# A change to a kernel

A Trainium2 kernel in raw Bass. Each change is traced through the code before it is run; then its result is given, and at the end why.

## The inputs

From the reference program:

~~~python
D_MODEL = 1024
BATCH = 1
SEQ = 512
DEPTH = 2
N_A_LAYERS = DEPTH // 2
N_B_LAYERS = DEPTH - N_A_LAYERS
SSM_EXPAND = 2
D_INNER = SSM_EXPAND * D_MODEL
SSM_HEAD_DIM = 64
SSM_HEADS = D_INNER // SSM_HEAD_DIM
SSM_GROUPS = 4
SSM_STATE = 128
CONV_WIDTH = 4
CHUNK = 256
CONV_DIM = D_INNER + 2 * SSM_GROUPS * SSM_STATE
SSM_IN_DIM = D_INNER + CONV_DIM + SSM_HEADS
MLA_HEADS = 16
QK_NOPE = 64
QK_ROPE = 32
V_HEAD = 64
Q_LORA = 384
KV_LORA = 256
ROPE_BASE = 10000.0
Q_BLOCK = 128
MLA_IN_DIM = Q_LORA + MLA_HEADS * V_HEAD
EPS = 1e-6
DEPTH_2 = 1
CHUNK_2 = 128
A_WIDTH = D_MODEL
A_HEADS = 8
A_HEAD_DIM = A_WIDTH // A_HEADS
B_WIDTH = D_MODEL
B_GROUPS = 16
B_GROUP_DIM = B_WIDTH // B_GROUPS
CONV_WIDTH_2 = 3
D_FF = ((8 * D_MODEL // 3 + 127) // 128) * 128
N_IN = 2 * A_WIDTH + 3 * B_WIDTH + 2 * D_MODEL
_drawn_inputs = setup_inputs
def setup_inputs(seed=0):
    out = dict(first_inputs(seed))
    for name, value in second_inputs(seed + 1).items():
        if name != "x":
            out[name + "_2"] = value
    return out
def setup_inputs(seed=0):
    import zlib
    import numpy as np
    out = dict(_drawn_inputs(seed))
    spreads = {}
    factors = {'g_pre': 3.906,
     'ssm_conv_b': 4.161,
     'ssm_g_out': 6.064,
     'kv_g_in': 8.0,
     'kv_g_latent': 8.0,
     'mla_g_q': 8.0,
     'g_final': 82.313,
     'sgu_norm_2': 100.375,
     'sgu_b_2': 92.041,
     'ffn2_norm_2': 20.116,
     'ssm_D': 2.926,
     'ffn1_norm_2': 8.0,
     'mix_norm_2': 3.879,
     'conv_w_2': 3.138,
     'w_proj_b_2': 3.172}
    for name, (base, spread) in spreads.items():
        noise = np.random.default_rng([zlib.crc32(name.encode()), seed]).standard_normal(out[name].shape)
        drawn = base * np.exp(spread * noise) if base else spread * noise
        out[name] = __import__('jax').numpy.asarray(drawn.astype(out[name].dtype))
    for name, factor in factors.items():
        out[name] = (out[name] * factor).astype(out[name].dtype)
    return out
~~~

## The kernel

This version passes the check below. Parts that the changes do not touch are left out, as marked.

~~~python
from collections import defaultdict
from contextlib import ExitStack
import numpy as np
import concourse.bass as bass
from concourse import mybir
F32 = mybir.dt.float32
F32R = mybir.dt.float32r
BF16 = mybir.dt.bfloat16
I32 = mybir.dt.int32
ACT = mybir.ActivationFunctionType
ALU = mybir.AluOpType
AX = mybir.AxisListType
D = 1024
S = 512
KT = D // 128
EPS = 1e-6
FT = 22
NR = 4
NS = 3
AHEAD = NS - 1
N_CONST = 16
BIG = -3.0e38
SCALE = 96 ** -0.5
MAGIC = 12582912.0
PI = float(np.float32(np.pi)) - 2e-7
OFF = [0, 512, 896, 1152]
# ... lines 27 to 32 stand in the diff
        ("sgu_norm", 8), ("conv_w2", 24), ("ffn2_norm", 8), ("final_norm", 8), ("dt_bias", 1), ("A_log", 1),
        ("inv", 1), ("sign", 1)]
def vec_columns():
    at, out = 0, {}
    for name, n in VECS:
        out[name] = (at, n)
        at += n
    return out, at
# ... lines 41 to 62 stand in the diff
    seq += [("ssm_out_a", k) for k in range(8)]
    seq += [("ssm_out_b", n) for n in range(8)]
# ... lines 65 to 69 left out
    for f in ("ffn1", "ffn2"):
# ... lines 71 to 73 left out
        if f == "ffn1":
# ... lines 75 to 78 left out
            for j in range(8):
                seq += [("mix_in", 32 + j), ("proj_a", j), ("mix_in", 40 + j), ("proj_b", j)]
            seq += [("mix_out", n) for n in range(8)]
# ... lines 82 to 95 stand in the diff
        del gates[:]
        steps.append(("tile", n, mine, side))
        for what, m in mine:
            if what == "zgate" and m % 4 == 3:
                due.append((no + 1, ("gfold", m // 4)))
                due.append((no + 2, ("gsum", m // 4)))
# ... lines 102 to 116 stand in the diff
        if n < 16:
            steps.append(("zed", n))
# ... lines 119 to 145 stand in the diff
        steps.append(("y", q))
# ... lines 147 to 152 left out
def turn_pieces():
    rest, out = 2 * np.pi, []
    for _ in range(4):
# ... lines 156 to 171 left out
    def up(self):
        self.n += 1
        return self.h
class Waits:
    def __init__(self, engine):
        self.engine = engine
        self.met = {}
    def wait_ge(self, sem, value):
        if self.met.get(sem.name, 0) < value:
            self.met[sem.name] = value
            self.engine.wait_ge(sem, value)
class Banks:
    def __init__(self):
        self.bank, self.full, self.empty, self.before, self.top = {}, {}, {}, {}, {}
    def place(self, key, bank, full, empty):
        self.bank[key], self.full[key], self.empty[key] = bank, full, empty
        self.before[key] = self.top.get(bank)
        self.top[bank] = key
class Ring:
    def __init__(self, ids):
        self.ids, self.at = ids, 0
    def next(self):
        b = self.ids[self.at % len(self.ids)]
        self.at += 1
        return b
class Squares:
    def __init__(self):
        self.slot, self.square, self.folded, self.gone = {}, {}, {}, {}
        self.n, self.turn, self.last = 0, 0, [None, None]
    def add(self, key):
        self.n += 1
        self.square[key] = self.n
# ... lines 204 to 209 left out
    def fold(self, key):
        self.folded[key] = len(self.folded) + 1
# ... lines 212 to 214 left out
def build_in(nc, dr, out, top):
    def sem(name):
        return top.enter_context(nc.semaphore(name))
    def sb(name, shape, dt=F32, stack=top):
        return stack.enter_context(nc.sbuf_tensor(name, shape, dt))
    raw = [sb(f"raw{i}", [128, 1024]) for i in range(NR)]
    wr = [sb(f"wr{i}", [128, 1024], F32R) for i in range(NS)]
    wl = [sb(f"wl{i}", [128, 1024], F32R) for i in range(NS)]
    XR = sb("XR", [128, KT, S], F32R)
    XL = sb("XL", [128, KT, S], F32R)
    H = sb("H", [128, KT, S])
    SQ = [sb(f"SQ{i}", [128, S]) for i in range(2)]
    ACC = sb("ACC", [128, S])
    TB = sb("TB", [128, S])
    RS = sb("RS", [128, S])
    cols, nv = vec_columns()
    vec = sb("vec", [128, nv])
    ident = sb("ident", [128, 128])
    ones = sb("ones", [128, 128])
    identb = sb("identb", [128, 128], BF16)
    mneg = sb("mneg", [128, 128], BF16)
    SV, SS, RN, RQ, RT, RP, GV, GW, GN = [sb(n, [128, 4]) for n in ("SV", "SS", "RN", "RQ", "RT", "RP", "GV", "GW",
                                                                     "GN")]
    gain2 = sb("gain2", [128, KT])
    PB = [top.enter_context(nc.psum_tensor(f"pb{i}", [128, S], F32)) for i in range(8)]
# ... lines 240 to 245 stand in the diff
    before = sb("before", [128, 128], F32, ph2)
    U = [sb(f"U{i}", [128, S + 3], F32, ph2) for i in range(2)]
    CV = [sb(f"CV{i}", [128, S], F32, ph2) for i in range(2)]
    XD = sb("XD", [128, 4, 4, 128], F32, ph2)
    BC = sb("BC", [128, 2, S], F32, ph2)
    CB = [sb(f"CB{i}", [128, 1280], F32, ph2) for i in range(2)]
    LL = [sb(f"LL{i}", [128, 2, 1664], F32, ph2) for i in range(2)]
    CH = sb("CH", [64, S], F32R, ph2)
    HQ = sb("HQ", [128, 128], F32R, ph2)
    DT, T1, T2, T3, CM = [sb(n, [128, 128], F32, ph2) for n in ("DT", "T1", "T2", "T3", "CM")]
    DTT = sb("DTT", [128, 4, 32], F32, ph2)
    NCT = sb("NCT", [128, 4, 32], F32, ph2)
    CMT = sb("CMT", [128, 4, 32], F32, ph2)
    negA = sb("negA", [128, 1], F32, ph2)
    prior = sb("prior", [128, 1], F32, ph2)
# ... lines 261 to 281 left out
    ph = ExitStack()
# ... lines 283 to 288 left out
    VG = sb("VG", [128, 4, 1024], F32, ph2)
# ... lines 290 to 308 left out
    def col(name, i=0):
        at = cols[name][0] + i
# ... lines 311 to 316 stand in the diff
    s_res = sem("s_res")
# ... lines 318 to 327 stand in the diff
    s_dec, s_ll, s_mul, s_y, s_yn = sem("s_dec"), sem("s_ll"), sem("s_mul"), sem("s_y"), sem("s_yn")
    s_zed, s_zsilu, s_zg, s_ynorm = sem("s_zed"), sem("s_zsilu"), sem("s_zg"), sem("s_ynorm")
    s_yhi, s_ylo = sem("s_yhi"), sem("s_ylo")
    s_rotarg, s_sin, s_rot = sem("s_rotarg"), sem("s_sin"), sem("s_rot")
    s_craw, s_kr, s_krope, s_ckhi, s_cklo = [sem("s_" + n) for n in ("craw", "kr", "krope", "ckhi", "cklo")]
    s_cqhi, s_cqlo = sem("s_cqhi"), sem("s_cqlo")
    s_rk, s_tq, s_sg, s_sgs, s_v, s_vt = sem("s_rk"), sem("s_tq"), sem("s_sg"), sem("s_sgs"), sem("s_v"), sem("s_vt")
    s_qp, s_kp, s_qe, s_qt, s_kh = sem("s_qp"), sem("s_kp"), sem("s_qe"), sem("s_qt"), sem("s_kh")
# ... lines 336 to 338 left out
    s_hn, s_ga, s_gs, s_up, s_hg, s_hhi, s_hlo = [sem("s_" + n) for n in ("hn", "ga", "gs", "up", "hg", "hhi", "hlo")]
    s_vg, s_vsq, s_vgn, s_ug, s_ugg = [sem("s_" + n) for n in ("vg", "vsq", "vgn", "ug", "ugg")]
    s_mt, s_g1, s_gu, s_yahi, s_yalo = [sem("s_" + n) for n in ("mt", "g1", "gu", "yahi", "yalo")]
    s_c1, s_mid, s_cwx, s_ybhi, s_yblo = [sem("s_" + n) for n in ("c1", "mid", "cwx", "ybhi", "yblo")]
    s_e, s_es, s_proj, s_mg, s_mghi, s_mglo = [sem("s_" + n) for n in ("e", "es", "proj", "mg", "mghi", "mglo")]
    s_fin = sem("s_fin")
    seq = unit_order()
    unit = {name: i for i, name in enumerate(seq)}
    steps, last_gates, tail = ssm_steps()
    convs = [x[1] for x in steps if x[0] == "conv"]
    conv_no = {n: i for i, n in enumerate(convs)}
# ... lines 350 to 358 left out
    def whole(name, n):
# ... lines 360 to 368 stand in the diff
            for n in {"m1": ("m1", "m2"), "m2": ()}.get(s, (s,)):
# ... lines 370 to 375 left out
    bk = Banks()
# ... lines 377 to 389 stand in the diff
                    bk.place("spread x", 3, (s_spread, spreads["x"] + 1), (s_rs, 1))
# ... lines 391 to 401 left out
                    bk.place("sum " + s, 3, (s_sums, sums_no[s]), (s_sv, taken[s]))
# ... lines 403 to 408 stand in the diff
        elif what == "y":
# ... lines 410 to 415 left out
    ring = Ring([0, 1, 2])
# ... lines 417 to 421 left out
    ring = Ring([4, 5, 6, 0, 1])
# ... lines 423 to 438 left out
    ring = Ring([0, 1])
# ... lines 440 to 460 left out
    ring = Ring([0, 1, 2, 4, 5, 6])
# ... lines 462 to 464 left out
        ring = Ring([0, 1, 2, 4, 5, 6, 7])
# ... lines 466 to 490 left out
    ring, mring = Ring([0, 1, 2]), Ring([4, 5, 6, 7])
# ... lines 492 to 496 left out
    ring = Ring([0, 1, 2, 4, 5, 6, 7])
# ... lines 498 to 512 left out
    def width(j):
        return dr[seq[j][0]][seq[j][1]].shape[1]
    block = top.enter_context(nc.Block())
    @block.sync
    def _(e):
        w = Waits(e)
        for j in range(len(seq)):
            name, n = seq[j]
            if j >= NR:
# ... lines 522 to 528 stand in the diff
                w.wait_ge(s_xlo, tile_x(5, 7))
                w.wait_ge(s_sq, sq.square["mx", 7])
                e.dma_start(BB[:, :], dr["sgu_b"]).then_inc(s_bias, 16)
                e.dma_start(WS[:, :, :], dr["sgu_w"]).then_inc(s_ws, 16)
# ... lines 533 to 537 left out
    def _(e):
# ... lines 539 to 546 left out
        def opened(key):
            old = bk.before[key]
            if old is not None:
                w.wait_ge(*bk.empty[old])
            return PB[bk.bank[key]]
# ... lines 552 to 554 left out
            return e.matmul(o, l, xr, start=False, stop=last)
# ... lines 556 to 562 stand in the diff
            m.then_inc(s_sums, 1)
# ... lines 564 to 570 left out
        def tile_of(key, name, n, xr, xl, k=KT, ready=None, side=None):
# ... lines 572 to 579 stand in the diff
                m = three(o[:, :], r[:, c], l[:, c], xr[:, t, :], xl[:, t, :], t == 0, t == k - 1)
            m.then_inc(s_unit, 1)
        def ssm_side(what, *m):
            if what == "xsum":
                sums("x")
            elif what == "xscale":
# ... lines 586 to 591 stand in the diff
                o = opened("flip")
                w.wait_ge(s_dt, 1)
                w.wait_ge(s_cm, 1)
                e.transpose(o[:, 0:128], DT[:, :], ident[:, :])
                e.transpose(o[:, 128:256], CM[:, :], ident[:, :]).then_inc(s_flip, 1)
# ... lines 597 to 614 left out
        def decays(q):
            w.wait_ge(s_chh, 1)
            w.wait_ge(s_chl, 1)
            for h in (2 * q, 2 * q + 1):
# ... lines 619 to 624 stand in the diff
            w.wait_ge(s_mul, q + 1)
# ... lines 626 to 630 left out
            m.then_inc(s_y, 1)
# ... lines 632 to 639 stand in the diff
                    heads(n)
# ... lines 641 to 661 left out
        def latents():
# ... lines 663 to 673 left out
            def side(i):
                if i == 0:
                    spread("kv")
                if i == 2:
                    sums("ck")
                if i == 4:
                    spread("ck")
                if i == 8:
                    sums("cq")
# ... lines 683 to 689 stand in the diff
                    o = opened(("v", hf, i))
# ... lines 691 to 774 left out
        def ffn(f):
            name = f"ffn{f + 1}"
            def side(j):
                if f == 0 and j == 1:
                    sums("m1", 0, "m")
                    sums("m2", 4, "m")
                if f == 0 and j == READY[0]:
                    spread("both")
                if f == 0 and j == READY[0] + 2:
                    spread("first")
                if f == 1 and j == 0:
                    sums("f2")
                if f == 1 and j == READY[1]:
# ... lines 788 to 794 stand in the diff
                    r, l = take(name + "_out", 3 * c + n)
# ... lines 796 to 801 left out
        def second_mixer():
# ... lines 803 to 837 left out
            for j in range(8):
# ... lines 839 to 841 left out
                w.wait_ge(s_yblo, 8)
# ... lines 843 to 849 stand in the diff
        ffn(0)
# ... lines 851 to 855 left out
    def _(e):
# ... lines 857 to 859 left out
        def hi():
            j = n_hi[0]
            n_hi[0] += 1
            if j >= len(seq):
                return
            w.wait_ge(s_raw[j % NR], 16 * (j // NR + 1))
            if j >= NS:
                w.wait_ge(s_unit, j - NS + 1)
            e.activation(wr[j % NS][:, 0:width(j)], raw[j % NR][:, 0:width(j)], ACT.Copy).then_inc(s_hi, 1)
        def square(key, src, gain=1.0):
            i = sq.slot.get(key)
            if i is None:
                e.activation(accs[key[0]][:, :], src, ACT.Square, scale=gain).then_inc(s_sq, 1)
                return
            if sq.gone[key] is not None:
                w.wait_ge(*sq_gone(sq.gone[key]))
            e.activation(SQ[i][:, :], src, ACT.Square, scale=gain).then_inc(s_sq, 1)
# ... lines 877 to 881 left out
        def gate(what, n):
            if what == "cgate":
                i = conv_no[n]
                dst = YN[:, n - 16, :] if n < 32 else BC[:, (n - 32) // 4, :]
                w.wait_ge(s_conv, i + 1)
                if n >= 32 and n % 4:
                    w.wait_ge(s_mix, 4 * (n % 4))
                e.activation(dst, CV[i % 2][:, :], ACT.Silu).then_inc(s_silu, 1)
            elif what == "zgate":
                w.wait_ge(s_zg, n + 1)
                if n % 4 == 0 and n >= 8:
# ... lines 893 to 905 stand in the diff
                o = PB[bk.bank["decay", h]]
                w.wait_ge(*bk.full["decay", h])
                w.wait_ge(s_nct, 1)
                if q >= 2:
                    w.wait_ge(s_y, q - 1)
                for k in range(4):
                    m = e.activation(v[:, 512 * k:512 * k + 128], o[:, 128 * k:128 * k + 128], ACT.Relu,
# ... lines 913 to 921 left out
        def y_hi(t):
            w.wait_ge(s_ynorm, t + 1)
            e.activation(YR[:, t, :], YN[:, t, :], ACT.Copy).then_inc(s_yhi, 1)
        def after_residual(stage, n, session, st, gain):
            w.wait_ge(s_res, 8 * stage + n + 1)
            square((session, n), H[:, n, :])
            if gain is not None:
                x_hi(n, H[:, n, :], col(gain, n))
# ... lines 930 to 940 stand in the diff
                    e.activation(T1[:, :], T1[:, :], ACT.Exp, scale=-1.0).then_inc(s_dtexp, 1)
                elif what == "zed":
                    i = n % 2
                    w.wait_ge(s_zed, n + 1)
# ... lines 945 to 1066 left out
        def second_mixer():
            for hf in range(2):
                for k in range(4):
                    hi()
                for i in range(4):
                    part = VG[:, i, 512 * hf:512 * hf + 512]
# ... lines 1073 to 1092 left out
            for j in range(8):
# ... lines 1094 to 1100 left out
                e.activation(MG[:, 0, j, :], CW[j % 2][:, :], ACT.Copy).then_inc(s_mghi, 1)
            for n in range(8):
# ... lines 1103 to 1108 stand in the diff
        w.wait_ge(s_vec, 16)
# ... lines 1110 to 1119 stand in the diff
        attention()
# ... lines 1121 to 1124 left out
    def _(e):
# ... lines 1126 to 1128 left out
        def lo():
            j = n_lo[0]
# ... lines 1131 to 1136 stand in the diff
        def fold(*key):
            w.wait_ge(s_sq, sq.square[key])
            acc = accs[key[0]]
            if key[1] > 1:
                w.wait_ge(s_fold, sq.folded[key[0], key[1] - 1])
            i = sq.slot[key]
            e.tensor_tensor(acc[:, :], acc[:, :], SQ[i][:, :], ALU.add).then_inc(s_fold, 1)
# ... lines 1144 to 1167 left out
        def root(key, n=D):
# ... lines 1169 to 1172 left out
        def row_scale(key):
            b = bk.bank["spread " + key]
            w.wait_ge(*bk.full["spread " + key])
            e.tensor_copy(RS[:, :], PB[b][:, :]).then_inc(s_rs, 1)
        def sum_of(key, n):
            w.wait_ge(*bk.full["sum " + key])
            if key != "g0":
# ... lines 1180 to 1191 stand in the diff
            w.wait_ge(c.h, c.n)
            e.scalar_tensor_tensor(out=T1[:, :], in0=DT[:, :], scalar=-1.0, in1=DT[:, :], op0=ALU.mult,
                                   op1=ALU.max).then_inc(s_dtabs, 1)
# ... lines 1195 to 1201 stand in the diff
                e.tensor_scalar(T1[:, :], DT[:, :], negA[:, 0:1], None, ALU.mult)
                e.memset(T2[:, :], 1.0).then_inc(c.up(), 1)
                w.wait_ge(c.h, c.n)
                e.tensor_tensor_scan(CM[:, :], T2[:, :], T1[:, :], 0.0, ALU.mult, ALU.add).then_inc(s_cum, 1)
            elif what == "zgate":
                yn = YN[:, n, :]
                w.wait_ge(s_zsilu, n + 1)
                w.wait_ge(s_yn, n + 1)
                e.tensor_tensor(yn, yn, SZ[n % 2][:, :], ALU.mult).then_inc(s_zg, 1)
                if n % 4 >= 2:
                    fold(f"g{n // 4}", n % 4 - 1)
# ... lines 1213 to 1238 stand in the diff
                w.wait_ge(*bk.full["mix", g, k])
                e.tensor_tensor(CB[g % 2][:, OFF[k]:OFF[k] + n], PB[bk.bank["mix", g, k]][:, 0:n], tri[:, 0:n],
                                ALU.mult).then_inc(s_cb, 1)
            elif what == "tok":
                t = m[0]
                j, h = t % 4, 2 * t
                w.wait_ge(*bk.full["tok", t])
                w.wait_ge(s_nct, 1)
                if t >= 4:
                    w.wait_ge(s_y, t - 3)
                e.tensor_tensor(XD[:, :, j, :].rearrange("p s (a d) -> p s a d", a=2),
                                PB[bk.bank["tok", t]][:, :].rearrange("p (s a d) -> p s a d", s=4, a=2),
                                DTT[:, :, h:h + 2].unsqueeze(3).to_broadcast([128, 4, 2, 64]), ALU.mult).then_inc(s_xd, 1)
# ... lines 1252 to 1261 left out
        def conv(n):
            i, ch = conv_no[n], n - 16
            u, cv = U[i % 2], CV[i % 2][:, :]
            w.wait_ge(*bk.full["p", n])
            w.wait_ge(s_rs, 1)
            e.tensor_tensor(u[:, 3:3 + S], PB[bk.bank["p", n]][:, :], RS[:, :], ALU.mult).then_inc(s_u, 1)
            w.wait_ge(s_u, i + 1)
            if i >= 2:
                w.wait_ge(s_silu, i - 1)
            e.tensor_scalar(cv, u[:, 0:S], col("conv_w", 4 * ch), col("conv_b", ch), ALU.mult, ALU.add).then_inc(c.up(), 1)
            for k in range(1, 4):
                w.wait_ge(c.h, c.n)
                e.scalar_tensor_tensor(out=cv, in0=u[:, k:k + S], scalar=col("conv_w", 4 * ch + k), in1=cv, op0=ALU.mult,
                                       op1=ALU.add).then_inc(then(s_conv, k == 3), 1)
# ... lines 1276 to 1278 left out
        def residual(stage, n, key, half=False):
# ... lines 1280 to 1324 left out
            yield
# ... lines 1326 to 1342 stand in the diff
                    key = ("p", n)
                    w.wait_ge(*bk.full[key])
                    e.tensor_tensor(SZ[n % 2][:, :], PB[bk.bank[key]][:, :], RS[:, :], ALU.mult).then_inc(s_zed, 1)
# ... lines 1346 to 1569 left out
        def second_mixer():
# ... lines 1571 to 1642 left out
            for j in range(8):
# ... lines 1644 to 1657 left out
                e.tensor_tensor(MG[:, 1, j, :], m, MG[:, 0, j, :].bitcast(F32), ALU.subtract).then_inc(s_mglo, 1)
            for n in range(8):
                lo()
                residual(3, n, ("mx", n))
                after_residual(n, "f2", 6, "ffn2_norm")
# ... lines 1663 to 1677 stand in the diff
        latents()
# ... lines 1679 to 1689 left out
    def _(e):
        w = Waits(e)
# ... lines 1692 to 1739 stand in the diff
                w.wait_ge(s_spread, spreads[key])
            e.tensor_scalar(dst[:, :].bitcast(I32), GV[:, :].bitcast(I32), -0.5, float(0x5F3759DF), ALU.mult,
                            ALU.add).then_inc(c.up(), 1)
# ... lines 1743 to 1750 left out
def lhs_tiles(w, cols):
    k = w.shape[0] // 128
    w = w[:, cols].reshape(k, 128, -1, 128)
    return np.ascontiguousarray(w.transpose(2, 1, 0, 3)).reshape(w.shape[2], 128, k * 128)
# ... lines 1755 to 1758 left out
def lay_out(inputs):
# ... lines 1760 to 1767 stand in the diff
        lhs_tiles(w, np.arange(512, 1024)).reshape(4, 128, 2, 1024).transpose(0, 2, 1, 3)).reshape(8, 128, 1024)
# ... lines 1769 to 1771 left out
    f["mla_in"] = lhs_tiles(z["mla_w_in"][0], np.arange(1408))
    up = z["kv_w_up"].reshape(256, 16, 128)
    f["ukv_v"] = rows_of(np.ascontiguousarray(up[:, :, 64:]).reshape(256, 1024), 512)
    base = np.arange(16)[:, None] * 96
# ... lines 1776 to 1793 left out
    def fold(a):
        return a.reshape(-1, 128).T
# ... lines 1796 to 1812 left out
def program(nc, f):
    dr = {}
    for n, a in f.items():
        dt = I32 if n == "positions" else F32
        dr[n] = nc.dram_tensor("in_" + n, a.shape, dt, kind="ExternalInput").ap()
    out = nc.dram_tensor("out_0", (8, 128, 512), F32, kind="ExternalOutput").ap()
    for n in ("ffn1_out", "ffn2_out"):
        dr[n] = Units(dr[n])
# ... lines 1821 to 1836 left out
~~~

## The check

Each version is built for the chip and then run in the instruction-level simulator with its race detector on. The run must end, and the outputs must be finite and agree with the reference within bounds. A version can fail by a data race, a semaphore race, a deadlock, NaN or inf, wrong values, a read of memory that it has not written, or a refusal by the build. The simulator fills memory that was never written with NaN and refuses most reads of bytes that still belong to an earlier tile.

## Change 1, to the kernel above

~~~diff
--- before.py
+++ after.py
@@ -27,6 +27,7 @@
 POFF = [0, 128, 384, 768]
 TOFF = [0, 512, 1024, 896]
 READY = [3, 1]
+POOL_LO = range(3, 9)
 MLA_ORDER = [3, 4, 5, 6, 0, 1, 2, 7, 8, 9, 10]
 VECS = [("g_pre0", 8), ("g_pre1", 8), ("conv_w", 96), ("conv_b", 24), ("ssm_D", 16), ("g_out", 16),
         ("kv_g_in", 8), ("kv_g_latent", 2), ("g_q", 3), ("g_final", 8), ("ffn1_norm", 8), ("mix_norm", 8),
@@ -41,22 +42,20 @@
 def conv_units(g):
     return [32 + g, 36 + g] + [16 + 4 * g + j for j in range(4)]
 def pair_units():
-    z, out = 0, []
-    for g in range(4):
-        rest = conv_units(g + 1) if g < 3 else []
-        for j in range(4):
-            mine = []
-            for i in range(2):
-                if rest and not (i == 1 and j % 2 == 1):
-                    mine.append(rest.pop(0))
-                else:
-                    mine.append(z)
-                    z += 1
-            out.append(mine)
+    rest = [n for g in (1, 2, 3) for n in conv_units(g)]
+    out, z = [[0, 1]], 2
+    for q in range(1, 16):
+        mine = []
+        for i in range(2):
+            if rest and not (i == 1 and q in (2, 4, 6, 8)):
+                mine.append(rest.pop(0))
+            else:
+                mine.append(z)
+                z += 1
+        out.append(mine)
     return out
 def unit_order():
-    seq = [("ssm_in", 40)]
-    seq += [("ssm_in", n) for n in conv_units(0)]
+    seq = [("ssm_in", n) for n in conv_units(0)]
     for units in pair_units():
         seq += [("ssm_in", n) for n in units]
     seq += [("ssm_in", 14), ("ssm_in", 15)]
@@ -82,14 +81,14 @@
     return seq
 def ssm_steps():
     steps, due, gates, no = [], [], [], 0
-    def tile(n):
+    def tile(n, early=()):
         nonlocal no
         no += 1
         now = [x for x in due if x[0] <= no]
-        side = []
+        side = list(early)
         for x in now:
             due.remove(x)
-            side.append(x[1])
+            side.append((7, x[1]))
             if x[1][0] == "gsum":
                 due.append((no + 3, ("gscale", x[1][1])))
         mine = gates[:]
@@ -102,15 +101,13 @@
     def conv(n):
         steps.append(("conv", n))
         gates.append(("cgate", n))
-        if n < 32:
-            wait = 2 if n >= 20 else 3
-            due.append((no + wait + (n == 16), ("tok", n - 16)))
-        elif n >= 36:
+        if 20 <= n < 32:
+            due.append((no + 2, ("tok", n - 16)))
+        elif n >= 37:
             g = n - 36
-            wait = 2 if g else 3
-            due.append((no + wait, ("mix", g, 0)))
-            due.append((no + wait, ("mix", g, 1)))
-            due.append((no + wait + 1, ("mix", g, 2)))
+            due.append((no + 2, ("mix", g, 0)))
+            due.append((no + 2, ("mix", g, 1)))
+            due.append((no + 3, ("mix", g, 2)))
             due.append((no + 4, ("mix", g, 3)))
     def unit(n):
         tile(n)
@@ -119,27 +116,37 @@
             gates.append(("zgate", n))
         else:
             conv(n)
-    early = conv_units(0)
-    tile(40)
-    due.append((2, ("xsum",)))
-    due.append((3, ("xscale",)))
-    tile(early[0])
-    tile(early[1])
+    tile(32)
+    steps.append(("dtraw", 0))
+    tile(36, [(4, ("xsum",))])
     steps.append(("dt", 0))
-    gates.append(("dtsum", 0))
-    due.append((6, ("prior",)))
-    conv(early[0])
-    conv(early[1])
-    due.append((7, ("flip",)))
-    for n in early[2:]:
-        unit(n)
+    tile(16, [(1, ("xscale",))])
+    conv(32)
+    tile(17, [(6, ("prior",))])
+    conv(36)
+    tile(18, [(6, ("flip",))])
+    conv(16)
+    tile(19, [(5, ("mix", 0, 0)), (5, ("mix", 0, 1))])
     steps.append(("decay", 0))
+    conv(17)
+    tile(0, [(3, ("mix", 0, 2)), (3, ("mix", 0, 3)), (4, ("tok", 0))])
+    conv(18)
+    steps.append(("decay", 1))
+    steps.append(("mul", 0))
+    tile(1, [(6, ("tok", 1))])
+    steps.append(("zed", 0))
+    conv(19)
+    steps.append(("zed", 1))
+    steps.append(("y", 0))
+    due += [(9, ("tok", 2)), (10, ("tok", 3))]
+    gates.append(("zgate", 0))
     for q, (one, two) in enumerate(pair_units()):
         if q == 0:
-            unit(one)
+            continue
+        if q == 2:
+            gates.append(("zgate", 1))
         steps.append(("mul", q))
-        if q > 0:
-            unit(one)
+        unit(one)
         if q < 15:
             steps.append(("decay", q + 1))
         unit(two)
@@ -240,6 +247,7 @@
     ph = ExitStack()
     YN = sb("YN", [128, 16, S], F32, ph)
     SZ = [sb(f"SZ{i}", [128, S], F32, ph) for i in range(2)]
+    DW = sb("DW", [128, KT, 32], F32, ph)
     ph2 = ExitStack()
     tri = sb("tri", [128, S], F32, ph2)
     pick = sb("pick", [64, 32], F32R, ph2)
@@ -311,6 +319,7 @@
         return vec[:, at:at + 1]
     s_raw = [sem(f"s_raw{i}") for i in range(NR)]
     s_x = [sem(f"s_x{i}") for i in range(KT)]
+    s_dw = sem("s_dw")
     s_vec, s_pos, s_bias, s_ws, s_out = sem("s_vec"), sem("s_pos"), sem("s_bias"), sem("s_ws"), sem("s_out")
     s_hi, s_lo, s_unit = sem("s_hi"), sem("s_lo"), sem("s_unit")
     s_xhi, s_xlo = sem("s_xhi"), sem("s_xlo")
@@ -318,10 +327,11 @@
     s_sq, s_fold, s_sums, s_sv = sem("s_sq"), sem("s_fold"), sem("s_sums"), sem("s_sv")
     s_groot, s_root, s_spread, s_rs, s_vroot = [sem("s_" + n) for n in ("groot", "root", "spread", "rs", "vroot")]
     s_const, s_warm = sem("s_const"), sem("s_warm")
+    s_xsq, s_xpart, s_xall = sem("s_xsq"), sem("s_xpart"), sem("s_xall")
     a_step, v_step, g_step = Chain(sem("s_act_step")), Chain(sem("s_dve_step")), Chain(sem("s_pool_step"))
-    s_dtev, s_dtabs, s_dtexp, s_dtrec, s_dtrelu, s_dt = [sem("s_dt" + n) for n in ("ev", "abs", "exp", "rec", "relu", "")]
+    s_dww, s_dtraw, s_dtev, s_dtabs, s_dtexp, s_dt = [sem("s_dt" + n) for n in ("w", "raw", "ev", "abs", "exp", "")]
     s_nega, s_cum, s_prior, s_pv = sem("s_nega"), sem("s_cum"), sem("s_prior"), sem("s_pv")
-    s_cm, s_hq, s_chh, s_chl = sem("s_cm"), sem("s_hq"), sem("s_chh"), sem("s_chl")
+    s_cm, s_cml, s_hq, s_chh, s_chl = [sem("s_" + n) for n in ("cm", "cml", "hq", "chh", "chl")]
     s_flip, s_nct = sem("s_flip"), sem("s_nct")
     s_u, s_conv, s_silu = sem("s_u"), sem("s_conv"), sem("s_silu")
     s_mix, s_cb, s_tok, s_xd = sem("s_mix"), sem("s_cb"), sem("s_tok"), sem("s_xd")
@@ -360,9 +370,9 @@
         return s_unit, unit[name, n] + 1
     def tile_x(stage, t):
         return 8 * stage + t + 1
-    sizes = {"x": 8, "g0": 4, "g1": 4, "g2": 4, "g3": 4, "kv": 8, "ck": 2, "cq": 3, "m1": 8, "m2": 8, "mx": 8, "f2": 8,
+    sizes = {"g0": 4, "g1": 4, "g2": 4, "g3": 4, "kv": 8, "ck": 2, "cq": 3, "m1": 8, "m2": 8, "mx": 8, "f2": 8,
              "fin": 8}
-    accs = {n: TB if n in ("g1", "g3", "m2") else ACC for n in sizes}
+    accs = {n: TB if n in ("g1", "g3", "m2") else ACC for n in ("x", *sizes)}
     sq = Squares()
     for s in sizes:
         for c in range(sizes[s]):
@@ -377,13 +387,15 @@
     ring, tring, cring = Ring([0, 1, 4, 5, 6, 7]), Ring([2, 3]), Ring([4, 5])
     for what, n, *more in steps:
         if what == "tile":
+            if n == 0:
+                ring = Ring([0, 1])
             if n == 33:
-                ring, tring = Ring([0, 1]), Ring([2, 7])
+                tring = Ring([2, 7])
             if n == 14:
                 tring = Ring([2])
-            empty = (s_dtev, 1) if n == 40 else (s_zed, n + 1) if n < 16 else (s_u, conv_no[n] + 1)
+            empty = (s_zed, n + 1) if n < 16 else (s_u, conv_no[n] + 1)
             bk.place(("p", n), ring.next(), whole("ssm_in", n), empty)
-            for side, *m in more[1]:
+            for _, (side, *m) in more[1]:
                 if side == "xsum":
                     bk.place("sum x", 3, (s_sums, sums_no["x"]), (s_sv, taken["x"]))
                 elif side == "xscale":
@@ -403,6 +415,8 @@
                 elif side == "gscale":
                     s = f"g{m[0]}"
                     bk.place("spread " + s, tring.next(), (s_spread, spreads[s] + 1), (s_ynorm, 4 * m[0] + 4))
+        elif what == "dtraw":
+            bk.place("dt", 2, (s_dtraw, 1), (s_dtev, 1))
         elif what == "decay":
             for h in (2 * n, 2 * n + 1):
                 bk.place(("decay", h), cring.next(), (s_dec, h + 1), (s_ll, h + 1))
@@ -522,7 +536,7 @@
                 w.wait_ge(s_lo, j - NR + 1)
             e.dma_start(raw[j % NR][:, 0:width(j)], dr[name][n]).then_inc(s_raw[j % NR], 16)
             if j == 0:
-                for t in range(KT):
+                for t in range(0, KT, 2):
                     e.dma_start(H[:, t, :], dr["x"][t]).then_inc(s_x[t], 16)
             if j == unit["ffn1_out", 23] + AHEAD + NR:
                 w.wait_ge(*whole("ffn1_out", 23))
@@ -556,7 +570,11 @@
         def sums(key, at=0, bank=None):
             b = "sum " + (key if bank is None else bank)
             o = opened(b) if at == 0 else PB[bk.bank[b]]
-            w.wait_ge(s_fold, sq.folded[key, sizes[key] - 1])
+            if key == "x":
+                w.wait_ge(s_const, 3)
+                w.wait_ge(s_xall, 1)
+            else:
+                w.wait_ge(s_fold, sq.folded[key, sizes[key] - 1])
             for i in range(4):
                 m = e.matmul(o[:, at + i:at + i + 1], accs[key][:, 128 * i:128 * i + 128], ones[:, 0:1], start=True,
                              stop=True)
@@ -572,8 +590,8 @@
             o = opened(key)
             r, l = take(name, n)
             for t in range(k):
-                if t == k - 1 and side is not None:
-                    side()
+                if side is not None:
+                    side(t)
                 if ready is not None:
                     w.wait_ge(ready[0], ready[1] + t + 1)
                 c = slice(128 * t, 128 * t + 128)
@@ -586,6 +604,7 @@
                 spread("x")
             elif what == "prior":
                 o = opened("prior")
+                w.wait_ge(s_const, N_CONST)
                 w.wait_ge(s_cum, 1)
                 e.matmul(o[:, 0:1], before[:, :], CM[:, 127:128], start=True, stop=True).then_inc(s_prior, 1)
             elif what == "flip":
@@ -619,6 +638,15 @@
                 o = opened(("decay", h))
                 e.matmul(o[:, :], pick[:, h:h + 1].to_broadcast([64, 128]), CH[:, :], start=True,
                          stop=True).then_inc(s_dec, 1)
+        def step_sizes():
+            o = opened("dt")
+            w.wait_ge(s_dww, 1)
+            for t in range(KT):
+                w.wait_ge(s_x[t], 16)
+                for q in range(4):
+                    m = e.matmul(o[32 * q:32 * q + 32, 0:128], DW[:, t, :], H[:, t, 128 * q:128 * q + 128], start=t == 0,
+                                 stop=t == KT - 1)
+            m.then_inc(s_dtraw, 1)
         def heads(q):
             j = q % 4
             y = opened(("y", q))
@@ -632,8 +660,10 @@
         def first_mixer():
             for what, n, *more in steps:
                 if what == "tile":
-                    tile_of(("p", n), "ssm_in", n, XR, XL, ready=(s_xlo, 0) if n == 40 else None,
-                            side=lambda: [ssm_side(*x) for x in more[1]])
+                    tile_of(("p", n), "ssm_in", n, XR, XL, ready=(s_xlo, 0) if n == 32 else None,
+                            side=lambda t: [ssm_side(*x) for at, x in more[1] if at == t])
+                elif what == "dtraw":
+                    step_sizes()
                 elif what == "decay":
                     decays(n)
                 elif what == "y":
@@ -683,7 +713,7 @@
                 if i == 10:
                     spread("cq")
             for i, n in enumerate(MLA_ORDER):
-                tile_of(("mi", n), "mla_in", n, XR, XL, ready=(s_xlo, 16), side=lambda: side(i))
+                tile_of(("mi", n), "mla_in", n, XR, XL, ready=(s_xlo, 16), side=lambda t: side(i) if t == 7 else None)
             w.wait_ge(s_cklo, 2)
             for hf in range(2):
                 for i in range(4):
@@ -788,7 +818,7 @@
                     spread("f2")
             for j in range(2 * FT):
                 tile_of((name, j % 2, j // 2), name + "_in", FT * (j % 2) + j // 2, XR, XL,
-                        ready=(s_xlo, 32 if f == 0 else 48), side=lambda: side(j))
+                        ready=(s_xlo, 32 if f == 0 else 48), side=lambda t: side(j) if t == 7 else None)
             for c in range(KT):
                 o = opened((name, 2, c))
                 for n in range(3):
@@ -843,7 +873,6 @@
                 tile_of(("proj", j, 1), "proj_b", j, YB[:, 0], YB[:, 1])
             for n in range(8):
                 tile_of(("mx", n), "mix_out", n, MG[:, 0], MG[:, 1], ready=(s_mglo, 0))
-        w.wait_ge(s_const, N_CONST)
         first_mixer()
         latents()
         attention()
@@ -893,13 +922,23 @@
                     w.wait_ge(s_sums, sums_no[f"g{n // 4 - 2}"])
                 square((f"g{n // 4}", n % 4), YN[:, n, :])
         def side(what, *m):
-            if what == "prior":
+            if what == "flip":
+                w.wait_ge(*bk.full["flip"])
+                e.activation(DTT[:, :, :].rearrange("p a b -> p (a b)"), PB[3][:, 0:128], ACT.Copy)
+                e.activation(CMT[:, :, :].rearrange("p a b -> p (a b)"), PB[3][:, 128:256], ACT.Copy)
+                e.activation(NCT[:, :, :].rearrange("p a b -> p (a b)"), PB[3][:, 128:256], ACT.Copy,
+                             scale=-1.0).then_inc(s_nct, 1)
+            elif what == "prior":
                 w.wait_ge(s_cm, 1)
                 e.activation(HQ[:, :], CM[:, :], ACT.Copy).then_inc(s_hq, 1)
                 w.wait_ge(s_hq, 1)
                 for q in range(4):
                     o = e.activation(CH[0:32, 128 * q:128 * q + 128], HQ[32 * q:32 * q + 32, :].bitcast(F32), ACT.Copy)
                 o.then_inc(s_chh, 1)
+                w.wait_ge(s_cml, 1)
+                for q in range(4):
+                    o = e.activation(CH[32:64, 128 * q:128 * q + 128], T1[32 * q:32 * q + 32, :], ACT.Copy)
+                o.then_inc(s_chl, 1)
         def decays(q):
             for h in (2 * q, 2 * q + 1):
                 v = LL[q % 2][:, h % 2, :]
@@ -930,11 +969,11 @@
         def first_mixer():
             for what, n, *more in steps:
                 if what == "tile":
-                    if n != 40:
+                    if n != 32:
                         hi()
                     for x in more[0]:
                         gate(*x)
-                    for x in more[1]:
+                    for _, x in more[1]:
                         side(*x)
                 elif what == "dt":
                     w.wait_ge(s_dtabs, 1)
@@ -1103,6 +1142,9 @@
                 hi()
                 after_residual(3, n, "f2", 6, "ffn2_norm")
         e.dma_start(vec[:, :], dr["vec"]).then_inc(s_vec, 16)
+        e.dma_start(DW[:, :, :], dr["dt_w"]).then_inc(s_dw, 16)
+        for t in range(1, KT, 2):
+            e.dma_start(H[:, t, :], dr["x"][t]).then_inc(s_x[t], 16)
         w.wait_ge(s_warm, 1)
         e.activation(RQ[:, :], RQ[:, :], ACT.Square)
         hi()
@@ -1110,10 +1152,11 @@
         for t in range(KT):
             w.wait_ge(s_x[t], 16)
             x_hi(t, H[:, t, :], col("g_pre0", t))
+        for i in range(5):
+            if i == 1:
+                hi()
+            e.activation((SQ + CV + [TB])[i][:, :], H[:, 3 + i, :], ACT.Square).then_inc(s_xsq, 1)
         hi()
-        hi()
-        for t in range(KT):
-            square(("x", t), H[:, t, :])
         e.activation(negA[:, :], col("A_log"), ACT.Exp).then_inc(c.up(), 1)
         first_mixer()
         latents()
@@ -1131,6 +1174,9 @@
             n_lo[0] += 1
             if j >= len(seq):
                 return
+            if j in POOL_LO:
+                return
+            w.wait_ge(s_lo, j)
             w.wait_ge(s_hi, j + 1)
             e.tensor_tensor(wl[j % NS][:, 0:width(j)], raw[j % NR][:, 0:width(j)],
                             wr[j % NS][:, 0:width(j)].bitcast(F32), ALU.subtract).then_inc(s_lo, 1)
@@ -1180,12 +1226,12 @@
                 w.wait_ge(s_groot, rooted[key][1] - 1)
             e.tensor_scalar(GV[:, :], PB[bk.bank["sum " + key]][:, 0:4], 1.0 / n, EPS, ALU.mult, ALU.add).then_inc(s_sv, 1)
         def softplus():
-            b = PB[bk.bank["p", 40]]
-            w.wait_ge(*bk.full["p", 40])
+            b = PB[bk.bank["dt"]]
+            w.wait_ge(*bk.full["dt"])
             w.wait_ge(s_rs, 1)
             for q in range(4):
                 r, k = slice(32 * q, 32 * q + 32), slice(128 * q, 128 * q + 128)
-                m = e.tensor_tensor(DT[r, :], b[r, k], RS[r, k], ALU.mult)
+                m = e.tensor_tensor(DT[r, :], b[r, 0:128], RS[r, k], ALU.mult)
             m.then_inc(s_dtev, 1)
             w.wait_ge(s_dtev, 1)
             e.tensor_scalar(DT[:, :], DT[:, :], col("dt_bias"), None, ALU.add).then_inc(c.up(), 1)
@@ -1195,7 +1241,24 @@
             w.wait_ge(s_dtexp, 1)
             e.tensor_scalar(T2[:, :], T1[:, :], 2.0, None, ALU.add).then_inc(c.up(), 1)
             w.wait_ge(c.h, c.n)
-            e.reciprocal(T3[:, :], T2[:, :]).then_inc(s_dtrec, 1)
+            e.reciprocal(T3[:, :], T2[:, :]).then_inc(c.up(), 1)
+            w.wait_ge(c.h, c.n)
+            e.tensor_tensor(T1[:, :], T1[:, :], T3[:, :], ALU.mult).then_inc(c.up(), 1)
+            e.tensor_scalar(DT[:, :], DT[:, :], 0.0, None, ALU.max)
+            w.wait_ge(c.h, c.n)
+            e.tensor_tensor(T2[:, :], T1[:, :], T1[:, :], ALU.mult).then_inc(c.up(), 1)
+            w.wait_ge(c.h, c.n)
+            e.tensor_scalar(T3[:, :], T2[:, :], 1.0 / 13, None, ALU.mult).then_inc(c.up(), 1)
+            for k in range(5, 0, -1):
+                w.wait_ge(c.h, c.n)
+                e.scalar_tensor_tensor(out=T3[:, :], in0=T3[:, :], scalar=1.0 / (2 * k + 1), in1=T2[:, :], op0=ALU.add,
+                                       op1=ALU.mult).then_inc(c.up(), 1)
+            w.wait_ge(c.h, c.n)
+            e.scalar_tensor_tensor(out=T3[:, :], in0=T3[:, :], scalar=1.0, in1=T1[:, :], op0=ALU.add,
+                                   op1=ALU.mult).then_inc(c.up(), 1)
+            w.wait_ge(c.h, c.n)
+            e.scalar_tensor_tensor(out=DT[:, :], in0=T3[:, :], scalar=2.0, in1=DT[:, :], op0=ALU.mult,
+                                   op1=ALU.add).then_inc(s_dt, 1)
         def gate(what, n):
             if what == "dtsum":
                 w.wait_ge(s_dt, 1)
@@ -1213,26 +1276,11 @@
         def side(what, *m):
             if what == "xsum":
                 root("x")
-            elif what == "xscale":
-                row_scale("x")
             elif what == "prior":
                 w.wait_ge(*bk.full["prior"])
                 e.tensor_copy(prior[:, :], PB[3][:, 0:1]).then_inc(s_pv, 1)
                 w.wait_ge(s_pv, 1)
                 e.tensor_scalar(CM[:, :], CM[:, :], prior[:, 0:1], None, ALU.add).then_inc(s_cm, 1)
-                w.wait_ge(s_hq, 1)
-                e.tensor_tensor(T1[:, :], CM[:, :], HQ[:, :].bitcast(F32), ALU.subtract).then_inc(c.up(), 1)
-                w.wait_ge(c.h, c.n)
-                for q in range(4):
-                    o = e.tensor_copy(CH[32:64, 128 * q:128 * q + 128], T1[32 * q:32 * q + 32, :])
-                o.then_inc(s_chl, 1)
-            elif what == "flip":
-                w.wait_ge(*bk.full["flip"])
-                o = PB[3]
-                e.tensor_copy(DTT[:, :, :].rearrange("p a b -> p (a b)"), o[:, 0:128])
-                e.tensor_copy(CMT[:, :, :].rearrange("p a b -> p (a b)"), o[:, 128:256])
-                e.tensor_scalar(NCT[:, :, :].rearrange("p a b -> p (a b)"), o[:, 128:256], -1.0, None,
-                                ALU.mult).then_inc(s_nct, 1)
             elif what == "mix":
                 g, k = m
                 n = S - 128 * k
@@ -1326,17 +1374,17 @@
         def first_mixer():
             for what, n, *more in steps:
                 if what == "tile":
-                    if n != 40:
+                    if n != 32:
                         for x in more[0]:
                             gate(*x)
                         lo()
-                    for x in more[1]:
+                    for _, x in more[1]:
                         side(*x)
                 elif what == "dt":
+                    row_scale("x")
                     softplus()
-                    w.wait_ge(c.h, c.n)
-                    w.wait_ge(s_dtrec, 1)
-                    e.tensor_scalar(DT[:, :], DT[:, :], 0.0, None, ALU.max).then_inc(s_dtrelu, 1)
+                    gate("dtsum", 0)
+                    w.wait_ge(s_const, N_CONST)
                 elif what == "conv":
                     conv(n)
                 elif what == "zed":
@@ -1663,15 +1711,26 @@
         e.memset(RQ[:, :], 0.0).then_inc(s_warm, 1)
         lo()
         w.wait_ge(s_vec, 16)
-        w.wait_ge(s_const, N_CONST)
         for i in range(2):
             e.memset(U[i][:, 0:3], 0.0).then_inc(c.up(), 1)
         for t in range(KT):
             x_lo(0, t, H[:, t, :], col("g_pre0", t))
         lo()
+        w.wait_ge(s_xsq, 2)
+        e.tensor_tensor(SQ[0][:, :], SQ[0][:, :], SQ[1][:, :], ALU.add).then_inc(c.up(), 1)
+        w.wait_ge(s_xsq, 3)
+        w.wait_ge(c.h, c.n)
+        e.tensor_tensor(SQ[0][:, :], SQ[0][:, :], CV[0][:, :], ALU.add).then_inc(c.up(), 1)
+        w.wait_ge(s_xsq, 4)
+        w.wait_ge(c.h, c.n)
+        e.tensor_tensor(SQ[0][:, :], SQ[0][:, :], CV[1][:, :], ALU.add).then_inc(c.up(), 1)
+        w.wait_ge(s_xpart, 1)
+        w.wait_ge(c.h, c.n)
+        e.tensor_tensor(ACC[:, :], ACC[:, :], SQ[0][:, :], ALU.add).then_inc(c.up(), 1)
+        w.wait_ge(s_xsq, 5)
+        w.wait_ge(c.h, c.n)
+        e.tensor_tensor(ACC[:, :], ACC[:, :], TB[:, :], ALU.add).then_inc(s_xall, 1)
         lo()
-        for t in range(1, KT):
-            fold("x", t)
         w.wait_ge(a_step.h, 1)
         e.tensor_scalar(negA[:, :], negA[:, :], -1.0, None, ALU.mult).then_inc(c.up(), 1)
         first_mixer()
@@ -1692,48 +1751,53 @@
         c = g_step
         e.memset(ident[:, :], 0.0).then_inc(s_const, 1)
         e.memset(ones[:, :], 1.0).then_inc(s_const, 1)
-        e.memset(tri[:, :], 1.0).then_inc(s_const, 1)
-        e.memset(identb[:, :], 0.0).then_inc(s_const, 1)
-        e.memset(before[:, :], 0.0).then_inc(s_const, 1)
-        e.memset(mneg[:, :], 0.0).then_inc(s_const, 1)
-        e.memset(pick[:, :].bitcast(F32), 0.0).then_inc(s_const, 1)
-        w.wait_ge(s_const, 7)
+        w.wait_ge(s_const, 2)
         e.affine_select(out=ident[:, :], in_=ident[:, :], compare_op=ALU.not_equal, fill=1.0, base=0,
                         pattern=[[-1, 128]], channel_multiplier=1).then_inc(s_const, 1)
+        g = cols["g_pre0"][0]
+        w.wait_ge(s_vec, 16)
+        w.wait_ge(s_dw, 16)
+        e.tensor_tensor(DW[:, :, :], DW[:, :, :], vec[:, g:g + KT].unsqueeze(2).to_broadcast([128, KT, 32]),
+                        ALU.mult).then_inc(s_dww, 1)
+        w.wait_ge(s_x[0], 16)
+        e.tensor_tensor(ACC[:, :], H[:, 0, :], H[:, 0, :], ALU.mult).then_inc(c.up(), 1)
+        for t in (1, 2):
+            part = CB[0][:, 512 * (t - 1):512 * t]
+            w.wait_ge(s_x[t], 16)
+            e.tensor_tensor(part, H[:, t, :], H[:, t, :], ALU.mult).then_inc(c.up(), 1)
+            w.wait_ge(c.h, c.n)
+            e.tensor_tensor(ACC[:, :], ACC[:, :], part, ALU.add).then_inc(c.up() if t == 1 else s_xpart, 1)
+        e.memset(tri[:, :], 1.0).then_inc(s_const, 1)
+        e.memset(before[:, :], 0.0).then_inc(s_const, 1)
+        e.memset(pick[:, :].bitcast(F32), 0.0).then_inc(s_const, 1)
+        e.memset(identb[:, :], 0.0).then_inc(s_const, 1)
+        e.memset(mneg[:, :], 0.0).then_inc(s_const, 1)
+        w.wait_ge(s_const, 8)
+        e.affine_select(out=tri[:, :], in_=tri[:, :], compare_op=ALU.is_ge, fill=0.0, base=0, pattern=[[1, S]],
+                        channel_multiplier=-1).then_inc(s_const, 1)
+        e.affine_select(out=pick[:, :], in_=pick[:, :].bitcast(F32), compare_op=ALU.not_equal, fill=1.0, base=0,
+                        pattern=[[-1, 32]], channel_multiplier=1).then_inc(s_const, 1)
+        for i, d in enumerate((32, 64, 96)):
+            w.wait_ge(s_const, 10 + i)
+            e.affine_select(out=before[:, :], in_=before[:, :], compare_op=ALU.not_equal, fill=1.0, base=-d,
+                            pattern=[[1, 128]], channel_multiplier=-1).then_inc(s_const, 1)
+        e.affine_select(out=pick[:, :], in_=pick[:, :].bitcast(F32), compare_op=ALU.not_equal, fill=1.0, base=-32,
+                        pattern=[[-1, 32]], channel_multiplier=1).then_inc(s_const, 1)
         e.affine_select(out=identb[:, :], in_=identb[:, :], compare_op=ALU.not_equal, fill=1.0, base=0,
                         pattern=[[-1, 128]], channel_multiplier=1).then_inc(s_const, 1)
-        e.affine_select(out=tri[:, :], in_=tri[:, :], compare_op=ALU.is_ge, fill=0.0, base=0, pattern=[[1, S]],
-                        channel_multiplier=-1).then_inc(s_const, 1)
-        for i, d in enumerate((32, 64, 96)):
-            if i:
-                w.wait_ge(s_const, 10 + i)
-            e.affine_select(out=before[:, :], in_=before[:, :], compare_op=ALU.not_equal, fill=1.0, base=-d,
-                            pattern=[[1, 128]], channel_multiplier=-1).then_inc(s_const, 1)
         e.affine_select(out=mneg[:, :], in_=mneg[:, :], compare_op=ALU.is_ge, fill=BIG, base=0, pattern=[[-1, 128]],
                         channel_multiplier=1).then_inc(s_const, 1)
-        e.affine_select(out=pick[:, :], in_=pick[:, :].bitcast(F32), compare_op=ALU.not_equal, fill=1.0, base=0,
-                        pattern=[[-1, 32]], channel_multiplier=1).then_inc(s_const, 1)
-        w.wait_ge(s_const, 15)
-        e.affine_select(out=pick[:, :], in_=pick[:, :].bitcast(F32), compare_op=ALU.not_equal, fill=1.0, base=-32,
-                        pattern=[[-1, 32]], channel_multiplier=1).then_inc(s_const, 1)
         def mul(o, a, b):
             w.wait_ge(c.h, c.n)
             e.tensor_tensor(o[:, :], a[:, :], b[:, :], ALU.mult).then_inc(c.up(), 1)
-        w.wait_ge(s_dtrec, 1)
-        e.tensor_tensor(T1[:, :], T1[:, :], T3[:, :], ALU.mult).then_inc(c.up(), 1)
-        mul(T2, T1, T1)
-        w.wait_ge(c.h, c.n)
-        e.tensor_scalar(T3[:, :], T2[:, :], 1.0 / 13, None, ALU.mult).then_inc(c.up(), 1)
-        for k in range(5, 0, -1):
-            w.wait_ge(c.h, c.n)
-            e.tensor_scalar(T3[:, :], T3[:, :], 1.0 / (2 * k + 1), None, ALU.add).then_inc(c.up(), 1)
-            mul(T3, T3, T2)
-        w.wait_ge(c.h, c.n)
-        e.tensor_scalar(T3[:, :], T3[:, :], 1.0, 2.0, ALU.add, ALU.mult).then_inc(c.up(), 1)
-        mul(T3, T3, T1)
-        w.wait_ge(s_dtrelu, 1)
-        w.wait_ge(c.h, c.n)
-        e.tensor_tensor(DT[:, :], T3[:, :], DT[:, :], ALU.add).then_inc(s_dt, 1)
+        for j in POOL_LO:
+            if j == 5:
+                w.wait_ge(s_hq, 1)
+                e.tensor_tensor(T1[:, :], CM[:, :], HQ[:, :].bitcast(F32), ALU.subtract).then_inc(s_cml, 1)
+            w.wait_ge(s_lo, j)
+            w.wait_ge(s_hi, j + 1)
+            e.tensor_tensor(wl[j % NS][:, 0:width(j)], raw[j % NR][:, 0:width(j)],
+                            wr[j % NS][:, 0:width(j)].bitcast(F32), ALU.subtract).then_inc(s_lo, 1)
         for key, dst in (("g0", GN), ("g1", GN), ("g2", GN), ("g3", GN), ("ck", RT), ("cq", GN)):
             w.wait_ge(s_sv, taken[key])
             if key in ("g1", "g2", "g3"):
@@ -1760,8 +1824,8 @@
     z = {n: np.asarray(a) for n, a in inputs.items()}
     f = {}
     w = z["ssm_w_in"][0]
-    dtc = np.tile(np.arange(5120, 5152), 4)
-    f["ssm_in"] = lhs_tiles(w, np.concatenate([np.arange(5120), dtc]))
+    f["ssm_in"] = lhs_tiles(w, np.arange(5120))
+    f["dt_w"] = np.ascontiguousarray(w[:, 5120:5152].reshape(8, 128, 32).transpose(1, 0, 2))
     w = z["ssm_w_out"][0]
     f["ssm_out_a"] = rows_of(w[:, 0:512], 512)
     f["ssm_out_b"] = np.ascontiguousarray(
~~~

### Trace

1. Hunks in order.
- `POOL_LO = range(3, 9)` names the weight low parts 3..8.
- `pair_units`, `unit_order` drop tile 40 and reorder units.
- `tile`, `conv`, `unit` and the prologue of `ssm_steps` give sides a trip number `t` and start pair 0 by hand.
- `DW` [128, 8, 32] F32 joins `ph`; new semaphores `s_dw`, `s_xsq`, `s_xpart`, `s_xall`, `s_dww`, `s_dtraw`, `s_cml`.
- `sizes` loses "x"; bank 2 is placed for "dt"; the tile ring becomes [0, 1] at tile 0.
- Sync loads even `H` tiles; ScalarE loads `vec`, `DW` and odd `H` tiles.
- PE: `sums("x")` waits differ, `side(t)`, `step_sizes`; the global `N_CONST` wait moves to "prior".
- ScalarE takes the flip copies, the `CH` low half and five x squares.
- VectorE sums squares, does all of softplus but the exponential, skips `lo` 3..8.
- GpSimd scales `DW`, squares `H` 0..2, reorders constants, forms `T1`, and does `lo` 3..8.
- `lay_out` splits off `dt_w`.

2. Units by hand. The sequence begins 32, 36, 16, 17, 18, 19, 0, 1, as j = 0..7, then 33 and 37. For q=1..11 `rest` gives 33,37 / 20,z2 / 21,22 / 23,z3 / 34,38 / 24,z4 / 25,26 / 27,z5 / 35,39 / 28,29 / 30,31. Pairs 12..15 take z6..z13, then come 14 and 15: all 40 units once. The PE prologue order agrees with this list.

3. Space. Top tensors: 100352 for the large buffers, 1028 for `vec` (257 columns), 1536 constants, 176 small: 103092. `YN`, `SZ`, `DW`: 37888. The printed `ph2` tensors up to `prior`: 66720. The sum is 207700 of about 212992 bytes, so the added 1024 fits. Allocations in the left-out lines cannot be added.

4. Is `step_sizes` legal? The stationary operand is [128, 32], the moving one [128, 128], both F32 in SBUF; outputs start at partitions 0, 32, 64, 96. The Trainium skill's TensorE page allows those column positions. Four groups are open in bank 2, each with `start=t == 0`. The PSUM page makes the clear cover one bank × quadrant, and the four outputs are four quadrants, so no group wipes another. `w.wait_ge(s_dww, 1)` and `w.wait_ge(s_x[t], 16)` cover the operands. `DW` holds w·g_pre0 in k-tile layout, and `b[r, 0:128]` times `RS[r, k]` picks tokens 128q.. for quadrant q. The values agree.

5. The x square sum. GpSimd gives H0²+H1²+H2² in `ACC`, using `CB[0]` halves; every read of a fresh product follows `w.wait_ge(c.h, c.n)` (chain value 2, then 4). ScalarE writes H3..H7 to SQ0, SQ1, CV0, CV1, TB. VectorE adds them after `s_xsq` 2, 3, 4, then `s_xpart` and 5. Eight tiles, each once. Can `conv` overwrite CV while it is read? Those reads completed before `s_xall`, which precedes the sum, `RS` and `conv`. `CB[0]` is next written by mix(0,0), after VectorE's wait on `s_xpart`. Removing x from `sq` also removes its `s_sq` increments and folds, so the numbers stay in step. First g0 squares follow `s_zg`, hence VectorE's reads of SQ.

6. Constants count: 2 memsets, ident 3, five memsets 8, tri 9, pick 10, before 11..13, pick 14, identb 15, mneg 16. `w.wait_ge(s_const, 8)` guards memsets, `10 + i` guards each in-place `before`; by its i=2 wait of 12 the first pick has finished. `ones` and `ident` are ready at 3, as `sums("x")` asks. PE waits for 16 in "prior", before flip and decays; VectorE waits for 16 before its first `tri` read.

7. Two engines increment `s_lo`. Could a wait be met by the wrong increment? GpSimd trip j has `w.wait_ge(s_lo, j)` and VectorE has the same line, so increments 3→4, …, 8→9→10 form one chain. `wl` and raw reuse is covered by `w.wait_ge(s_hi, j + 1)`, since `hi` itself waits for `s_unit` j-2 and the load. ScalarE still runs three `hi` before the mixer.

8. A cycle around `s_hq`? ScalarE's hi index at unit u is u+2. At tile 17 it does hi 5 after unit 2 (16), the gate for 32, then waits for `s_cm`. VectorE's prior needs PE tile 17, j=3, whose `lo` is GpSimd trip 3 and precedes the `s_hq` wait. ScalarE then raises `s_hq`, GpSimd makes `T1` and `s_cml`, ScalarE writes `CH[32:64]`, `s_chl`. GpSimd trip 5 finds hi 5 issued. The last, trip 8, needs hi 8 at tile 0; VectorE's `lo` 9 is at tile 1. No cycle. `T1`'s earlier reader, the scan, ended before `s_cum`, far ahead of `s_hq`.

9. Softplus. T2=T1+2, T3=1/T2, T1=T1·T3, T2=T1², then five Horner trips k=5..1, `(T3+1)*T1`, and `2*T3+DT`. The former add-then-multiply order is kept. After T2=T1+2, each dependent line has `w.wait_ge(c.h, c.n)` before it; the relu of DT has no increment, but later waited increments on this FIFO engine follow it. `gate("dtsum", 0)` waits for `s_dt`. This closes by the chain.

10. Flip on ScalarE. `DTT`, `CMT`, `NCT` come from bank 3 after the full wait, with `s_nct` on the last copy. VectorE's first `tok` waits `s_nct` at tile 0, before mul 0; ScalarE's decays wait for it too.

11. Banks. Tiles 32,36,16,17,18,19 take 0,1,4,5,6,7; 0 and 1 take 0,1 again behind `s_u` 1 and 2. Decay 0 takes 4 behind conv 16, decay 1 takes 5 behind conv 17. conv 17 comes after decay 0 in the list: a hang? VectorE does tile 19's two mixes, filled at t=5 of that tile before PE reaches decays, then conv 17, needing only `s_silu` 2, from tile 18's gate. It closes. The allocation of mix, tok and y banks is left out, but `before` orders successive uses of a bank.

12. Prologue of group 0. mix(0,0) at tile 19 follows both BC gates (tiles 17, 18). tok 0 at tile 0 follows cgate 16 at tile 19; tok 1 at tile 1 follows cgate 17 at tile 0. tok 2 and 3 are due at no=9, 10: tiles 33 and 37, after cgates 18 and 19. Conv 19 needs `s_silu` 4, cgate 17: reached.

13. Later groups. mix(1) runs at no=12..14, q=2..3, before mul 4. mix(2) at 20..22, q=6..7, after mul 3, the last user of CB[0]. mix(3) at 28..30, after mul 7 and before mul 12. tok 4 lands at q=3 with y0 done; tok 12 at q=11 with y8 done; tok 15 at q=12, before y 15. XD reuse is never asked for before its y.

14. Early z gates. zgate 0 is handled in tile 33, just after y 0; zgate 1 in tile 20, just after y 1. VectorE waits `s_yn` 1 and 2 there. Its "y" branch is left out, so that step is not proved in the printed lines. SZ0 is rewritten by zed 2 only after zgate 1's tile, so its buffer is free.

15. Weighing. No fault was found. The riskiest new access is GpSimd's write of `wl` and `s_lo` beside VectorE; `w.wait_ge(s_lo, j)` with `w.wait_ge(s_hi, j + 1)` closes it. What remains is the unseen y branch and left-out uses of `side`. The forecast is a pass.

Verdict before the run: it passes the check (chance of passing: 80 in 100).

### Result

The version passed the check. It also gave the right result on a Trainium2 chip.

## Why change 1 passed

A near version failed with a data race:

~~~text
PsumBankConflict: PSUM bank conflict (core 0): Activation READ(pb3) and the earlier DVE READ(pb3) both use PSUM bank 3, partitions 0-31, and nothing orders them: the earlier instruction is DVE instruction #67 and engine Activation is only synchronized with DVE instructions through #66.
Prior Instruction I-12067 : DVE TensorScalarPtr wait:S[s_flip]>=1 out=[dt.float32@NCT_set:[[128, 128], [1, 128]]] in=[dt.float32@pb3_set+128:[[512, 128], [1, 128]], -1] op0=AluOpType.mult reverse0=False op1=AluOpType.bypass reverse1=False apply_transpose=False is_tensor_scalar_addr=False is_scalar_tensor_tensor=False is_tensor_tensor_scan=False negate_second_output=False  update:S[s_nct]++1
[cut]
~~~

From that version to this one (the hunks that bear on the fault; 2 others are left out):

~~~diff
--- before.py
+++ after.py
@@ -924,5 +926,7 @@
                 w.wait_ge(*bk.full["flip"])
                 e.activation(DTT[:, :, :].rearrange("p a b -> p (a b)"), PB[3][:, 0:128], ACT.Copy)
-                e.activation(CMT[:, :, :].rearrange("p a b -> p (a b)"), PB[3][:, 128:256], ACT.Copy).then_inc(s_cmt, 1)
+                e.activation(CMT[:, :, :].rearrange("p a b -> p (a b)"), PB[3][:, 128:256], ACT.Copy)
+                e.activation(NCT[:, :, :].rearrange("p a b -> p (a b)"), PB[3][:, 128:256], ACT.Copy,
+                             scale=-1.0).then_inc(s_nct, 1)
             elif what == "prior":
                 w.wait_ge(s_cm, 1)
@@ -942,5 +946,4 @@
                 w.wait_ge(*bk.full["decay", h])
                 w.wait_ge(s_nct, 1)
-                w.wait_ge(s_cmt, 1)
                 if q >= 2:
                     w.wait_ge(s_y, q - 1)
@@ -1279,9 +1282,4 @@
                 w.wait_ge(s_pv, 1)
                 e.tensor_scalar(CM[:, :], CM[:, :], prior[:, 0:1], None, ALU.add).then_inc(s_cm, 1)
-            elif what == "flip":
-                w.wait_ge(*bk.full["flip"])
-                o = PB[3]
-                e.tensor_scalar(NCT[:, :, :].rearrange("p a b -> p (a b)"), o[:, 128:256], -1.0, None,
-                                ALU.mult).then_inc(s_nct, 1)
             elif what == "mix":
                 g, k = m
@@ -1294,5 +1292,5 @@
                 j, h = t % 4, 2 * t
                 w.wait_ge(*bk.full["tok", t])
-                w.wait_ge(s_cmt, 1)
+                w.wait_ge(s_nct, 1)
                 if t >= 4:
                     w.wait_ge(s_y, t - 3)
~~~

The tightest place is bank 3 at "flip". One PE increment of `s_flip` frees every reader of that bank.

In the near version two engines waited on it and nothing more. DVE formed `NCT` from `o[:, 128:256]`, while Activation copied `DTT` and `CMT` from `PB[3]`. The message names the DVE read (`S[s_flip]>=1`, `update:S[s_nct]++1`). The Activation instruction is cut, so it is likely the `DTT` or `CMT` copy. Different columns do not help. The Trainium skill's PSUM page counts ScalarE-read against VectorE-read in one bank and quadrant as a collision, and the message applies the same rule.

Here the DVE branch is gone. Activation makes all three copies itself, in its own queue, and only the last, `scale=-1.0).then_inc(s_nct, 1)`, signals. `tok` and the decays wait for `s_nct`.

The earlier DVE read of bank 3, `e.tensor_copy(prior[:, :], PB[3][:, 0:1]).then_inc(s_pv, 1)`, is ordered too: `s_pv` leads to `s_cm`, for which the flip transposes wait before `s_flip`. What the bank's next user waits for depends on the flip's `place` call, which is left out.

The version passed the simulator and also gave the right result on a chip. The near version's effect on a chip is not run.

The trace in hindsight. The forecast was right. Step 10 came nearest: it recorded that `DTT`, `CMT` and `NCT` all come from bank 3 on ScalarE with `s_nct` on the last copy. It never asked whether a second engine reads that bank, the one question the near version failed on. Step 15 named the shared `s_lo` chain as the riskiest access; its recount holds, with GpSimd trips 3 to 8 and VectorE `lo` 9 at tile 1. The step 2 order, the step 3 bytes (207700), the step 6 constants (16) and the due tiles of steps 12 and 13 recount correctly. Steps 3, 11 and 14 rested partly on left-out lines; the pass settles those doubts for the simulator, and the chip run gave the right values.

To carry over. When work on one PSUM tile moves between engines, list every engine that reads that bank after the same semaphore: two reads by ScalarE and VectorE in one bank and quadrant, even of disjoint columns, need an order or a single reading engine.
